# A change to a kernel

A Trainium2 kernel in raw Bass. Each change is traced through the code before it is run; then its result is given, and at the end why.

## The inputs

From the reference program:

~~~python
D_MODEL = 1024
BATCH = 1
SEQ = 256
DEPTH = 2
CTX_LEN = 256
GRID_W = 64
N_HEADS = 8
N_KV_HEADS = 2
HEAD_DIM = 64
ATTN_W = N_HEADS * HEAD_DIM
KV_W = N_KV_HEADS * HEAD_DIM
CONV_W = D_MODEL - ATTN_W
MIX_W = ATTN_W + CONV_W
IN_W = ATTN_W + 2 * KV_W + 2 * CONV_W
CONV_K = 31
D_FF = 2816
N_EXPERTS = 8
TOP_K = 2
Q_BLOCK = 128
ROPE_THETA = 10000.0
EPS = 1e-6
kernel_name = "hybrid_attn_conformer_moe_prefix_dit"
_drawn_inputs = setup_inputs
def setup_inputs(seed: int = 0) -> dict:
    key = jax.random.key(seed)
    ks = jax.random.split(key, 32)
    f32 = jnp.float32
    n_dense = (DEPTH + 1) // 2
    n_moe = DEPTH // 2
    def nrm(k, shape, scale):
        return jax.random.normal(k, shape, f32) * scale
    return dict(
        x=nrm(ks[0], (BATCH, SEQ, D_MODEL), 1.0),
        c=nrm(ks[1], (BATCH, D_MODEL), 1.0),
        ctx=nrm(ks[2], (BATCH, CTX_LEN, D_MODEL), 1.0),
        c_ctx=nrm(ks[3], (D_MODEL,), 1.0),
        w_ada=nrm(ks[4], (DEPTH, D_MODEL, 6 * D_MODEL), D_MODEL ** -0.5),
        b_ada=nrm(ks[5], (DEPTH, 6 * D_MODEL), 0.01),
        norm1_g=1.0 + nrm(ks[6], (DEPTH, D_MODEL), 0.01),
        w_in=nrm(ks[7], (DEPTH, D_MODEL, IN_W), D_MODEL ** -0.5),
        q_norm_g=1.0 + nrm(ks[8], (DEPTH, HEAD_DIM), 0.01),
        k_norm_g=1.0 + nrm(ks[9], (DEPTH, HEAD_DIM), 0.01),
        dw_w=nrm(ks[10], (DEPTH, CONV_K, CONV_W), CONV_K ** -0.5),
        dw_b=nrm(ks[11], (DEPTH, CONV_W), 0.01),
        conv_ln_g=1.0 + nrm(ks[12], (DEPTH, CONV_W), 0.01),
        conv_ln_b=nrm(ks[13], (DEPTH, CONV_W), 0.01),
        w_out=nrm(ks[14], (DEPTH, MIX_W, D_MODEL), MIX_W ** -0.5),
        norm2_g=1.0 + nrm(ks[15], (DEPTH, D_MODEL), 0.01),
        ffn_w1=nrm(ks[16], (n_dense, D_MODEL, D_FF), D_MODEL ** -0.5),
        ffn_w3=nrm(ks[17], (n_dense, D_MODEL, D_FF), D_MODEL ** -0.5),
        ffn_w2=nrm(ks[18], (n_dense, D_FF, D_MODEL), D_FF ** -0.5),
        router_w=nrm(ks[19], (n_moe, D_MODEL, N_EXPERTS), D_MODEL ** -0.5),
        router_b=nrm(ks[20], (n_moe, N_EXPERTS), 0.01),
        exp_w1=nrm(ks[21], (n_moe, N_EXPERTS, D_MODEL, D_FF), D_MODEL ** -0.5),
        exp_w3=nrm(ks[22], (n_moe, N_EXPERTS, D_MODEL, D_FF), D_MODEL ** -0.5),
        exp_w2=nrm(ks[23], (n_moe, N_EXPERTS, D_FF, D_MODEL), D_FF ** -0.5),
        final_g=1.0 + nrm(ks[24], (D_MODEL,), 0.01),
    )
def setup_inputs(seed=0):
    import zlib
    import numpy as np
    out = dict(_drawn_inputs(seed))
    spreads = {}
    factors = {'norm1_g': 8.0,
     'q_norm_g': 8.0,
     'k_norm_g': 8.0,
     'dw_b': 8.0,
     'conv_ln_g': 4.259,
     'conv_ln_b': 5.171,
     'router_b': 30.343,
     'final_g': 32.361,
     'norm2_g': 3.202}
    for name, (base, spread) in spreads.items():
        noise = np.random.default_rng([zlib.crc32(name.encode()), seed]).standard_normal(out[name].shape)
        drawn = base * np.exp(spread * noise) if base else spread * noise
        out[name] = __import__('jax').numpy.asarray(drawn.astype(out[name].dtype))
    for name, factor in factors.items():
        out[name] = (out[name] * factor).astype(out[name].dtype)
    return out
~~~

## The kernel

This version passes the check below. Parts that the changes do not touch are left out, as marked.

~~~python
from contextlib import ExitStack
import concourse.bass as bass
from concourse import mybir
ALU = mybir.AluOpType
ACT = mybir.ActivationFunctionType
F32 = mybir.dt.float32
F32R = mybir.dt.float32r
AX = mybir.AxisListType.X
P = 128
D = 1024
KT = D // P
S = 256
TT = 2 * S
HD = 64
NQ = 512
NC = 4
# ... lines 17 to 21 left out
NE = 8
EPS = 1e-6
BLOCK = 32
BLOCKS = 3
C = BLOCK * BLOCKS
# ... lines 27 to 43 left out
MOD_TURNS = [(0, 0), (0, 1), (0, 2), (1, 1), (1, 2), (1, 0)]
# ... lines 45 to 53 left out
UNITS_HELD = len(RING_AT)
CH = 3
# ... lines 56 to 64 stand in the diff
    return OFF[0] + s * SLOT + third * UNIT
def unit_numbers():
    h, y, n = {}, {}, 0
    for g in range(NG + 1):
# ... lines 69 to 73 left out
        if g:
            for u in range(ROW_UNITS[(g - 1) % CH]):
                y[g - 1, u] = n
# ... lines 77 to 82 stand in the diff
COS = SEL + len(CONSTS) * P
# ... lines 84 to 90 stand in the diff
            return ctx.enter_context(nc.sbuf_tensor(name, [rows, cols], F32))
        def sem(name):
# ... lines 93 to 100 left out
        xT = sb("xT", KT * TT)
# ... lines 102 to 105 left out
        scr = sb("scratch", 8192)
        scr_r = view("scratch_halves", 8192, scr_base, 0)
        con_base = nc.sbuf_base
        con = sb("constants", NCONST)
# ... lines 110 to 114 left out
        mod = sb("modulation", 2 * 96)
        gain = sb("norm_gain", 4 * 16)
# ... lines 117 to 123 stand in the diff
        small = sb("mask_of_token", 2 * NE)
        eps = sb("eps", 1)
        spare = sb("spare", 8)
        row_at = ctx.enter_context(nc.sbuf_tensor("row_of_choice", [P, 4], mybir.dt.uint32))
        rows_kept = nc.dram_tensor("expert_rows", [(NE - 1) * C, D], F32, kind="Internal").ap()
        most = ctx.enter_context(nc.sbuf_tensor("most_tokens_of_an_expert", [P, 1], mybir.dt.int32))
        bank = [ctx.enter_context(nc.psum_tensor(f"bank{i}", [P, 512], F32)) for i in range(8)]
        xv = xT[:, :].rearrange("p (c t) -> p c t", c=KT)
        hv = hT[:, :].rearrange("p (c t) -> p c t", c=KT)
# ... lines 133 to 136 left out
        ident = const("ident")
# ... lines 138 to 156 left out
        held = nc.alloc_sbuf_tensor_at("gathered", [P, 3 * 2048], F32, offset=xT_base + 4 * 2048)
        rows_01, rows_2 = scr[:, 4096:4608], scr[:, 4608:5120]
        act_01, act_2 = scr[:, 5120:5632], scr[0:2 * BLOCK, 5632:6144]
# ... lines 160 to 175 stand in the diff
            return turned_at[g == NG - 1]
        def sums(g, b):
            return bank[3 * (g % 2) + b]
# ... lines 179 to 211 left out
        tok_mm, tok_ready, lg_mm, dm_ready, ed_ready, mask_ready, pos_mm, pos_ready = (
# ... lines 213 to 215 left out
        unit_done, h_done = sem("unit_done"), sem("h_done")
        sel_ready, tok_rest, gather_mm, gathered, row_mm, row_copied = (
            sem(n) for n in ["sel_ready", "tok_rest", "gather_mm", "gathered", "row_mm", "row_copied"])
        a_silu, a_tok, a_mm, a_t01, a_t2 = (sem(n) for n in ["a_silu", "a_tok", "a_mm", "a_t01", "a_t2"])
        y_shift, yt_ready, scatter_mm, scatter_added = (
            sem(n) for n in ["y_shift", "yt_ready", "scatter_mm", "scatter_added"])
        row_kept, row_index, row_back, row_added = (
            sem(n) for n in ["row_kept", "row_index", "row_back", "row_added"])
# ... lines 224 to 233 left out
        most_ready = sem("most_ready")
# ... lines 235 to 238 left out
        def slot(n, k, w, at=0, halves=False):
# ... lines 240 to 299 left out
        last = {}
        for n, (parts, free) in enumerate(fills):
# ... lines 302 to 371 left out
        def tap_order(l):
            if l == 0:
                order = [0] * 15 + [0, 1] * 15 + [1, 2] * 15 + [2, 3] * 15 + [3] * 15
            else:
                order = [1] * 20 + [1, 2] * 7 + [2] * 3 + [2, 3] * 20 + [3] * 10
            done, steps = [0] * NC, []
            before = {}
# ... lines 379 to 388 left out
        def fill_of(turn, i, r):
# ... lines 390 to 403 stand in the diff
            eng.wait_ge(most_ready, 1)
            n = eng.value_load(most[0:1, 0:1], min_val=0, max_val=S)
# ... lines 406 to 415 left out
        def _(sp):
            sp.dma_start(xtok[:, 0:2, :], t["x"][0].rearrange("(n p) d -> p n d", p=P)).then_inc(x_in, 16)
            sp.dma_start(xtok[:, 2:4, :], t["ctx"][0].rearrange("(n p) d -> p n d", p=P)).then_inc(ctx_in, 16)
            for n, (parts, free) in enumerate(fills):
# ... lines 420 to 423 left out
                if n == F[0]["qkv"]:
                    sp.dma_start(con[:, FIRST:], t["constants"][:, FIRST:]).then_inc(rest_in, 16)
                if n == F[0]["wo"][1]:
                    sp.dma_start(rw[:, :].rearrange("p (k e) -> p k e", k=KT),
                                 t["router_w"][0].rearrange("(k p) e -> p k e", p=P)).then_inc(vec_in, 16)
                    sp.dma_start(rb[:, :], t["router_b"][0:1, :].to_broadcast([P, NE])).then_inc(vec_in, 16)
            def load(v, dst, src):
                if v >= UNITS_HELD:
                    sp.wait_ge(unit_done, v - UNITS_HELD + 1)
                elif v < 7:
                    sp.wait_ge(mx_mm, 2 * IN_TILES)
                else:
# ... lines 436 to 455 stand in the diff
                        second(g - 1)
                second(NG - 1)
            def rows_stored(r, last):
                if last:
                    for n in range(2):
                        for half in range(2):
                            sp.wait_ge(outn, 2 * n + half + 1)
# ... lines 463 to 467 left out
        def _(pe):
# ... lines 469 to 539 left out
            for l in range(2):
                m = L[l]
                ns = len(segs[l])
                TQ = ns * S
# ... lines 544 to 881 left out
            def gather_first(r, i_):
# ... lines 883 to 886 left out
                ps = bank[FIRST_FILL_BANK[i_]]
                for c in range(2):
                    k = 2 * i_ + c
# ... lines 890 to 896 stand in the diff
                pe.wait_ge(sel_ready, SELECTS * r + turn + 1)
# ... lines 898 to 904 stand in the diff
                half, n = divmod(pr, 2)
# ... lines 906 to 908 left out
            def gate_rows():
                for half in range(2):
                    for c in range(4):
                        i = mm(bank[3][HD * half:HD * half + HD, c * P:(c + 1) * P],
                               mods[1][:, 40 + 4 * half + c, 0:1].to_broadcast([P, HD]), ident, start=True, stop=True)
                i.then_inc(row_mm, 1)
# ... lines 915 to 944 stand in the diff
                    v3, v1 = UNITS * r + H_UNIT[g, p, 0], UNITS * r + H_UNIT[g, p, 1]
                    w3, w1 = unit(v3, 2 * cw), unit(v1, 2 * cw)
                    landed_unit(v3)
# ... lines 948 to 963 stand in the diff
                    cw = chunk_width(g)
                    at01, at2 = turned(g)
                    v = UNITS * r + Y_UNIT[g, u]
# ... lines 967 to 975 stand in the diff
                        return divmod(tile, cw // P)
                    for i_ in range(2):
                        a, q = at(2 * u + i_)
                        for half in range(2):
                            for b in range(2):
                                c0 = q * P + b * HD + a * BLOCK
# ... lines 982 to 988 stand in the diff
                                    c0 = q2 * HD + a2 * BLOCK
                                    quarter = slice((2 * half + i2) * BLOCK, (2 * half + i2 + 1) * BLOCK)
                                    mm(bank[7][quarter, :], at2[:, c0:c0 + BLOCK], w2[:, i2, half * 512:(half + 1) * 512],
# ... lines 992 to 1009 stand in the diff
                        pe.wait_ge(gathered, FILLS * (r + 1))
                    for p in range(KT // 2):
                        if g == 0:
                            pe.wait_ge(gathered, fill_of(0, p + 1, r))
                        pair(g, p)
                        if g and p == 0:
                            turn(g - 1)
# ... lines 1017 to 1035 stand in the diff
                        for u in range(ROW_UNITS[(g - 1) % CH]):
                            if g == NG - 1 and u == 2:
                                turn(g)
                            second_unit(g - 1, u)
# ... lines 1040 to 1046 stand in the diff
        @block.gpsimd
# ... lines 1048 to 1054 stand in the diff
                                            ).then_inc(row_back, 16)
            rounds(pool, rows_fetched, lambda r, last: None)
        @block.scalar
        def _(act):
            act.dma_start(con[:, 0:FIRST], t["constants"][:, 0:FIRST]).then_inc(const_in, 16)
# ... lines 1060 to 1095 left out
            def modulation_rows(l, b):
                turn = MOD_TURNS.index((l, b))
# ... lines 1098 to 1172 left out
            for l in range(2):
                m = L[l]
                ns = len(segs[l])
                TQ = ns * S
# ... lines 1177 to 1374 left out
            f(lgT, bank[4][0:NE, 0:S], ACT.Copy).then_inc(lg_ready, 1)
            for b in range(4):
                act.wait_ge(tok_mm, b + 1)
                f(h2_hi[:, b % 2, (b // 2) * 512:(b // 2 + 1) * 512], bank[b][:, :], ACT.Copy).then_inc(tok_ready, 1)
# ... lines 1379 to 1422 stand in the diff
                if r:
                    act.wait_ge(row_added, 4 * r)
                    act.wait_ge(scatter_mm, 4 * r)
                for i_ in range(4):
# ... lines 1427 to 1443 stand in the diff
                if last:
# ... lines 1445 to 1460 left out
        def _(dve):
            chain = [0]
            def link(ins):
                chain[0] += 1
                ins.then_inc(dve_chain, 1)
                dve.wait_ge(dve_chain, chain[0])
            ts, tt, stt = dve.tensor_scalar, dve.tensor_tensor, dve.scalar_tensor_tensor
# ... lines 1468 to 1518 left out
            for l in range(2):
                m = L[l]
                ns = len(segs[l])
                TQ = ns * S
# ... lines 1523 to 1758 left out
            def both(a):
                return a.rearrange("p (v e) -> p v e", v=1).to_broadcast([P, 2, NE])
            lg, r1, s1, lg2, r2, s2, t1 = (rt[:, 16 * i:16 * i + 16].rearrange("p (n e) -> p n e", n=2)
                                           for i in range(7))
            m1, q1, m2, q2, dm, ed, den, g1, g2 = (per_token(i) for i in range(9))
# ... lines 1764 to 1783 left out
            def rows_rest_of(b):
                dve.wait_ge(tok_ready, b + 1)
                n, half = b % 2, b // 2
                tt(h2_lo[n][half], bank[b][:, :], h2_hi[:, n, half * 512:(half + 1) * 512].bitcast(F32),
                   ALU.subtract).then_inc(tok_rest, 1)
            rows_rest_of(0)
            dve.wait_ge(pos_mm, 1)
            tt(pv.rearrange("p e n -> p n e"), counts, lg2, ALU.add).then_inc(pos_ready, 1)
            dve.wait_ge(pos_ready, 1)
            def gates():
# ... lines 1794 to 1796 left out
                link(tt(g2, ed, g1, ALU.mult))
# ... lines 1798 to 1838 stand in the diff
                link(tt(share, rt[:, 126:130], taken, ALU.mult))
            def choice_added(r, i):
# ... lines 1841 to 1848 left out
                row = scr[:, 2048 + n * D:2048 + (n + 1) * D]
                stt(out=row, in0=chosen[i], scalar=share[:, i:i + 1], in1=row,
                    op0=ALU.mult, op1=ALU.add).then_inc(row_added, 1)
            def add(r, i_):
                n, half = divmod(i_, 2)
# ... lines 1854 to 1863 stand in the diff
                    elif turn == 1:
                        dve.wait_ge(*((gather_mm, fill_of(2, KT, r - 1)) if r else (row_mm, 4)))
                    elif turn == 2:
                        dve.wait_ge(gather_mm, fill_of(1, KT, r))
# ... lines 1868 to 1893 stand in the diff
                        half, n = divmod(pr, 2)
# ... lines 1895 to 1897 left out
                    dve.tensor_copy(gate_b, bank[3][:, :]).then_inc(row_copied, 1)
                select(0)
# ... lines 1900 to 1917 stand in the diff
                    elif g == 16:
                        select_last()
                    elif g == NG - 1:
# ... lines 1921 to 1927 stand in the diff
                    add(r, i_)
                if last:
                    def sum_of_squares(n):
                        dve.wait_ge(sqf, 2 * n + 2)
                        tt(att[:, 4 + n:5 + n], att[:, 2 * n:2 * n + 1], att[:, 2 * n + 1:2 * n + 2],
                           ALU.add).then_inc(sumf, 1)
                    def inverse(n):
                        dve.wait_ge(rootf, n + 1)
                        dve.reciprocal(att[:, 8 + n:9 + n], att[:, 6 + n:7 + n]).then_inc(invf, 1)
                    def rows_normalised(n):
                        dve.wait_ge(invf, n + 1)
                        for half in range(2):
                            row = ftok[:, n, half, :]
# ... lines 1941 to 1951 left out
def tables():
# ... lines 1953 to 1969 left out
    cols = [np.asarray(i[:, None] % 32 == np.arange(SEL)[None, :], np.float32)]
    cols += [np.asarray(m[n], np.float32) for n in CONSTS]
# ... lines 1972 to 1977 stand in the diff
        "exp_w1", "exp_w3", "exp_w2", "final_g"]
# ... lines 1979 to 1993 left out
~~~

## The check

Each version is built for the chip and then run in the instruction-level simulator with its race detector on. The run must end, and the outputs must be finite and agree with the reference within bounds. A version can fail by a data race, a semaphore race, a deadlock, NaN or inf, wrong values, a read of memory that it has not written, or a refusal by the build. The simulator fills memory that was never written with NaN and refuses most reads of bytes that still belong to an earlier tile. The race detector takes semaphore waits and drains, with what follows from them, as order. Queue order serves between TensorE's matmuls and transposes, except in the row-tile case below; on another engine it does not order a compute instruction's write after an earlier compute instruction's read, whatever the distance. It also counts as data races, when nothing orders them, two engines on one PSUM bank and 32-partition quadrant, reads included; two matmuls from different row tiles of one tiling mode into one bank and quadrant; and two Pool instructions in which different Q7 cores both read or both write the same 16 partitions, the cores being counted from each operand's start partition. A wait on an engine's compute instruction covers its earlier compute instructions. Most reads of SBUF or PSUM bytes last written under another tensor's name are refused, padding included.

## Change 1, to the kernel above

~~~diff
--- before.py
+++ after.py
@@ -56,9 +56,14 @@
 WIDTH = [1024, 1024, 768]
 NG = NE * CH
 ROW_UNITS = [w // 256 for w in WIDTH]
+SMALL = [1, 3, 5, 7]
+LARGE = [i for i in range(NE) if i not in SMALL]
+RANK_OF_POSITION = [0] + [1 + (SMALL + LARGE[1:]).index(i) for i in range(1, NE)]
+BLOCKS_OF = [2 if i in SMALL else BLOCKS for i in range(NE)]
+BLOCK_ORDER = [[1, 0] if i in SMALL else [0, 1, 2] for i in range(NE)]
 SELECTS = 4
-PLACE = [3, 4, 5, 6, 7, 1, 2, 0]
-GATHERS = [(0, 1), (2, 3, 4), (7, 5, 6)]
+PLACE = [3, 4, 5, 6, 1, 2, 3, 0]
+GATHERS = [(0,), (1, 2, 3), (7, 4, 5, 6)]
 FILLS = 4 + KT + KT + 1
 def unit_at(v):
     s, third = RING_AT[v % UNITS_HELD]
@@ -77,6 +82,13 @@
                 n += 1
     return h, y, n
 H_UNIT, Y_UNIT, UNITS = unit_numbers()
+def slots(i):
+    return BLOCK * BLOCKS_OF[i]
+def before(i, r, small, large):
+    each = [small if p in SMALL else large for p in range(NE)]
+    return r * sum(each) + sum(each[:i])
+def before_group(g, r, small, large):
+    return before(g // CH, r, CH * small, CH * large) + (g % CH) * (small if g // CH in SMALL else large)
 CONSTS = ["ident", "mean_d", "mean_head", "mean_conv", "rot", "halves", "before", "ones"]
 SEL = 8
 FIRST = SEL + 2 * P
@@ -84,7 +96,11 @@
 SIN = COS + S
 IOTA = SIN + S
 REV = IOTA + ROUNDS * C
-NCONST = REV + NE
+KEY = REV + NE
+RANK = KEY + NE
+CAP = RANK + NE
+LINE = CAP + NE
+NCONST = LINE + NE
 def backbone(nc, t, out):
     with ExitStack() as ctx:
         def sb(name, cols, rows=P):
@@ -117,7 +133,9 @@
         silu_c = sb("silu_c", 2 * KT + 32)
         rw = sb("router_w", KT * NE)
         rb = sb("router_b", NE)
+        att_base = nc.sbuf_base
         att = sb("softmax_stats", 4 * 32)
+        expert_at = nc.alloc_sbuf_tensor_at("expert_of_position", [P, NE], mybir.dt.int32, offset=att_base + 4 * 100)
         rt = sb("router_state", 2 * 80)
         posm = sb("slot_of_token", 2 * NE)
         comb = sb("gate_of_token", 2 * NE)
@@ -160,16 +178,18 @@
         turned_at = [(scr[:, 6144:6656], scr[:, 6656:6912]), (held[:, 5376:5888], held[:, 5888:6144])]
         gate_b = scr[:, 6912:7424]
         chosen = [held[:, 768 + i * D:768 + (i + 1) * D] for i in range(4)]
-        to_token = held[:, 4864:5376].rearrange("p (n v t) -> p n v t", n=2, v=2)
+        to_token = held[:, 4864:5120].rearrange("p (n t) -> p n t", n=2)
         xT_r = view("xT_halves", KT * TT, xT_base, 0)
-        sel_first = [xT_r[:, n * TT + S:n * TT + S + 2 * C] for n in range(2)]
-        sel_later = [xT_r[:, (2 + n) * TT:(2 + n) * TT + 3 * C] for n in range(2)]
-        sel_last = [xT[:, n * TT:n * TT + 2 * P] for n in range(2)]
+        sel_first = [xT_r[:, n * TT + S:n * TT + S + C] for n in range(2)]
+        sel_later = [xT_r[:, (2 + n) * TT:(2 + n) * TT + 4 * C] for n in range(2)]
+        sel_last = [xT[:, n * TT:n * TT + P] for n in range(2)]
         def unit(v, n):
             return ring[:, unit_at(v):unit_at(v) + 2 * n].rearrange("p (k n) -> p k n", k=2)
         def gathered_block(e, k, b):
             at = PLACE[e] * KT * C + k * C + b * BLOCK
             return held[:, at:at + BLOCK]
+        def act_rows(b):
+            return [act_01[0:HD, :], act_01[HD:P, :], act_2][b]
         def chunk_width(g):
             return WIDTH[g % CH] // 2
         def turned(g):
@@ -390,14 +410,20 @@
             return FILLS * r + [0, 4, 4 + KT][turn] + i
         def fills_at(g, spot):
             e, j = divmod(g, CH)
-            if e not in (1, 4):
-                return []
-            first = 3 * j + (0 if spot == 0 else 1)
-            return [(e // 3 + 1, i) for i in range(first, min(first + (1 if spot == 0 else 2), KT))]
+            return [(e // 2 + 1, 4 * (j - 1) + spot)] if e in (0, 2) and j else []
+        def fill_sums(g, spot):
+            return sums(g - 1, 2 - spot % 2)
         FIRST_FILL_BANK = [7, 6, 5, 3]
         SCATTER_BANK = [0, 1, 2, 5]
+        def kept_before(i, r):
+            each = [32 if p in SMALL else 64 for p in range(NE - 1)]
+            return r * sum(each) + sum(each[:i])
         pv = posm[:, 0:2 * NE].rearrange("p (e n) -> p e n", n=2)
         cv = comb[:, 0:2 * NE].rearrange("p (e n) -> p e n", n=2)
+        placed, gate_last = (att[:, a:a + n].rearrange("p (e n) -> p e n", n=2) for a, n in ((16, 2 * NE), (32, 2)))
+        of_position = scr[:, 7424:7488].rearrange("p (i e) -> p i e", e=NE)
+        parts = scr[:, 7488:7616]
+        key, rank, held_by, at_position, over, slots_by, line_by = (att[:, 40 + i * NE:48 + i * NE] for i in range(7))
         def rounds(eng, body, end):
             assert ROUNDS == 3
             body(0)
@@ -436,20 +462,26 @@
                     sp.wait_ge(L[1]["wo_mm"], 4 if v < 11 else KT)
                 sp.dma_start(dst, src).then_inc(unit_in[v % UNITS_HELD], 16)
             def expert_weights(r):
+                expert = {}
+                def of_expert(name, e):
+                    return t[name][0, e] if e == 0 else t[name][0, bass.ds(expert[e], 1)].rearrange("a k n -> (a k) n")
                 def first(g):
                     e, j = divmod(g, CH)
                     w = WIDTH[j]
+                    if e and j == 0:
+                        sp.wait_ge(most_ready, 1)
+                        expert[e] = sp.value_load(expert_at[0:1, e:e + 1], min_val=0, max_val=NE - 1)
                     for p in range(KT // 2):
                         for m, name in enumerate(["exp_w3", "exp_w1"]):
                             v = UNITS * r + H_UNIT[g, p, m]
-                            load(v, unit(v, w), t[name][0, e].rearrange("(k p) n -> p k n", p=P)[
+                            load(v, unit(v, w), of_expert(name, e).rearrange("(k p) n -> p k n", p=P)[
                                 :, 2 * p:2 * p + 2, j * 1024:j * 1024 + w])
                 def second(g):
                     e, j = divmod(g, CH)
                     for u in range(ROW_UNITS[j]):
                         v = UNITS * r + Y_UNIT[g, u]
                         f0 = j * 1024 + u * 256
-                        load(v, unit(v, D), t["exp_w2"][0, e][f0:f0 + 256, :].rearrange("(q p) n -> p q n", p=P))
+                        load(v, unit(v, D), of_expert("exp_w2", e)[f0:f0 + 256, :].rearrange("(q p) n -> p q n", p=P))
                 for g in range(NG):
                     first(g)
                     if g:
@@ -890,7 +922,7 @@
                     for v in range(2):
                         for n in range(2):
                             rows_ = h2_lo[n][k // 4][:, (k % 4) * P:(k % 4 + 1) * P] if v else h2_hi[:, n, k * P:(k + 1) * P]
-                            i = mm(ps[:, c * 2 * C:(c + 1) * 2 * C], rows_, sel_first[n],
+                            i = mm(ps[:, c * C:(c + 1) * C], rows_, sel_first[n],
                                    start=(v == 0 and n == 0), stop=(v == 1 and n == 1))
                 i.then_inc(gather_mm, 1)
             def gather_later(r, turn, k, ps):
@@ -898,7 +930,8 @@
                 for v in range(2):
                     for n in range(2):
                         rows_ = h2_lo[n][k // 4][:, (k % 4) * P:(k % 4 + 1) * P] if v else h2_hi[:, n, k * P:(k + 1) * P]
-                        i = mm(ps[:, 0:3 * C], rows_, sel_later[n],
+                        cols = C * len(GATHERS[turn])
+                        i = mm(ps[:, 0:cols], rows_, sel_later[n][:, 0:cols],
                                start=(v == 0 and n == 0), stop=(v == 1 and n == 1))
                 i.then_inc(gather_mm, 1)
             def residual_rows(pr):
@@ -915,30 +948,26 @@
             def slots_of_tokens(r, ps):
                 pe.wait_ge(sel_ready, SELECTS * r + 4)
                 for n in range(2):
-                    for v in range(2):
-                        at = (2 * n + v) * P
-                        i = pe.transpose(ps[:, at:at + P], sel_last[n][:, v * P:(v + 1) * P], ident)
+                    i = pe.transpose(ps[:, n * P:(n + 1) * P], sel_last[n], ident)
                 i.then_inc(gather_mm, 1)
             def scatter(n):
-                for v, rows_ in ((0, rows_01), (1, rows_2)):
-                    for half in range(2):
-                        part = slice(HD * half, HD * half + HD)
-                        i = mm(bank[SCATTER_BANK[2 * n + half]][:, :], to_token[part, n, v, :], rows_[part, :],
-                               start=(v == 0), stop=(v == 1))
-                        if v == 1:
-                            i.then_inc(scatter_mm, 1)
+                for half in range(2):
+                    part = slice(HD * half, HD * half + HD)
+                    mm(bank[SCATTER_BANK[2 * n + half]][:, :], to_token[part, n, :], rows_01[part, :],
+                       start=True, stop=True).then_inc(scatter_mm, 1)
             def experts(r):
                 def turn(g):
                     s01, s2 = sums(g, 0), sums(g, 1)
                     nq = chunk_width(g) // P
-                    pe.wait_ge(a_tok, 3 * (NG * r + g) + 2)
+                    pe.wait_ge(a_tok, before_group(g, r, 2, 3) + 2)
                     for q in range(nq):
                         i = pe.transpose(s01[:, q * P:(q + 1) * P], act_01[:, q * P:(q + 1) * P], ident)
                     i.then_inc(a_mm, 1)
-                    pe.wait_ge(a_tok, 3 * (NG * r + g) + 3)
-                    for q in range(nq):
-                        i = pe.transpose(s2[:, q * HD:(q + 1) * HD], act_2[:, q * P:(q + 1) * P], ident[0:HD, 0:HD])
-                    i.then_inc(a_mm, 1)
+                    if g // CH not in SMALL:
+                        pe.wait_ge(a_tok, before_group(g, r, 2, 3) + 3)
+                        for q in range(nq):
+                            i = pe.transpose(s2[:, q * HD:(q + 1) * HD], act_2[:, q * P:(q + 1) * P], ident[0:HD, 0:HD])
+                        i.then_inc(a_mm, 1)
                 def pair(g, p):
                     e = g // CH
                     cw = chunk_width(g)
@@ -948,16 +977,17 @@
                     landed_unit(v1)
                     for kk in range(2):
                         k = 2 * p + kk
-                        for b in range(BLOCKS):
+                        for b in BLOCK_ORDER[e]:
                             ps = sums(g, b)
+                            last = b == BLOCK_ORDER[e][-1]
                             for job in range(4):
                                 w = w1 if (job < 2) == (b == 1) else w3
                                 a = job % 2
                                 i = mm(ps[BLOCK * job:BLOCK * (job + 1), 0:cw], gathered_block(e, k, b),
                                        w[:, kk, a * cw:(a + 1) * cw], start=(k == 0), stop=(k == KT - 1))
-                                if kk == 1 and b == BLOCKS - 1 and a == 1:
+                                if kk == 1 and last and a == 1:
                                     i.then_inc(unit_done, 1)
-                            if k == KT - 1 and b < BLOCKS - 1:
+                            if k == KT - 1 and not last:
                                 i.then_inc(h_done, 1)
                 def second_unit(g, u):
                     e, j = divmod(g, CH)
@@ -967,9 +997,10 @@
                     w2 = unit(v, D)
                     if u == 0:
                         pe.wait_ge(a_t01, NG * r + g + 1)
-                        pe.wait_ge(a_t2, NG * r + g + 1)
+                        if e not in SMALL:
+                            pe.wait_ge(a_t2, before_group(g, r, 0, 1) + 1)
                         if j == 0 and NE * r + e:
-                            pe.wait_ge(yt_ready, 2 * (NE * r + e))
+                            pe.wait_ge(yt_ready, before(e, r, 1, 2))
                     landed_unit(v)
                     first, last = j == 0 and u == 0, j == CH - 1 and u == ROW_UNITS[j] - 1
                     def at(tile):
@@ -982,7 +1013,7 @@
                                 quarter = slice((2 * half + b) * BLOCK, (2 * half + b + 1) * BLOCK)
                                 i = mm(bank[6][quarter, :], at01[:, c0:c0 + BLOCK], w2[:, i_, half * 512:(half + 1) * 512],
                                        start=(first and i_ == 0), stop=(last and i_ == 1))
-                        if i_ == 0:
+                        if i_ == 0 and e not in SMALL:
                             for half in range(2):
                                 for i2 in range(2):
                                     a2, q2 = at(2 * u + i2)
@@ -992,18 +1023,16 @@
                                        start=first, stop=last)
                     i.then_inc(unit_done, 1)
                 if r:
-                    pe.wait_ge(yt_ready, 2 * NE * r)
+                    pe.wait_ge(yt_ready, before(0, r, 1, 2))
                     pe.wait_ge(scatter_added, 4 * r)
                 for i_ in range(4):
                     gather_first(r, i_)
                 for g in range(NG):
                     e, j = divmod(g, CH)
-                    if j == 0 and e == 2:
-                        pe.wait_ge(gathered, fill_of(1, KT, r))
-                    elif j == 0 and e == 5:
-                        pe.wait_ge(gathered, fill_of(2, KT, r))
-                    elif e in (1, 4) and j:
-                        pe.wait_ge(gathered, fill_of(e // 3 + 1, 3 * j, r))
+                    if e in (0, 2) and j == 2:
+                        pe.wait_ge(gathered, fill_of(e // 2 + 1, 4, r))
+                    if e in (1, 3) and j == 0:
+                        pe.wait_ge(gathered, fill_of(e // 2 + 1, KT, r))
                     if g == 1 and r == 0:
                         pe.wait_ge(row_copied, 5)
                     if g == NG - 1:
@@ -1017,19 +1046,16 @@
                         if g + r == 0 and p == 1:
                             pe.wait_ge(L[1]["x1"], KT)
                             pe.wait_ge(gathered, 4)
-                            pe.wait_ge(most_ready, 1)
+                            pe.wait_ge(pos_ready, 2)
                             for pr in range(4):
                                 residual_rows(pr)
                             gate_rows()
-                        if p in (0, 2):
-                            for turn_, k in fills_at(g, p):
-                                slot_ = 2 if p == 0 or k % 3 == 2 else 1
-                                if p:
-                                    if slot_ == 1:
-                                        pe.wait_ge(a_t2, NG * r + g)
-                                    else:
-                                        pe.wait_ge(gathered, fill_of(turn_, k - 1, r))
-                                gather_later(r, turn_, k, sums(g - 1, slot_))
+                        for turn_, k in fills_at(g, p):
+                            if p == 1 and (g - 1) // CH not in SMALL:
+                                pe.wait_ge(a_t2, before_group(g - 1, r, 0, 1) + 1)
+                            if p >= 2:
+                                pe.wait_ge(gathered, fill_of(turn_, k - 1, r))
+                            gather_later(r, turn_, k, fill_sums(g, p))
                         if g == NG - 2 and p == 2:
                             slots_of_tokens(r, sums(g - 1, 2))
                     if g:
@@ -1040,7 +1066,7 @@
                 for u in range(ROW_UNITS[CH - 1]):
                     second_unit(NG - 1, u)
             def last_scatter(r, last):
-                pe.wait_ge(yt_ready, 2 * NE * r + 2 * NE)
+                pe.wait_ge(yt_ready, before(0, r + 1, 1, 2))
                 for n in range(2):
                     scatter(n)
             rounds(pe, experts, last_scatter)
@@ -1048,7 +1074,7 @@
         def _(pool):
             def rows_fetched(r):
                 pool.wait_ge(row_index, r + 1)
-                pool.wait_ge(row_kept, 64 * (NE - 1) * (r + 1))
+                pool.wait_ge(row_kept, kept_before(NE - 1, r))
                 for i in range(4):
                     pool.indirect_dma_start(chosen[i], None, rows_kept[:, :],
                                             bass.IndirectOffsetOnAxis(ap=row_at[:, i:i + 1], axis=0)
@@ -1379,44 +1405,43 @@
             act.wait_ge(dm_ready, 1)
             f(rt[:, 122:124], rt[:, 120:122], ACT.Exp).then_inc(ed_ready, 1)
             def rows_kept_of(e, r):
-                done = 2 * (NE * r + e)
                 if r:
                     act.wait_ge(row_back, 64 * r)
-                for z, (rows_, b, n) in enumerate([(rows_01, 0, HD), (rows_2, 2, BLOCK)]):
-                    act.wait_ge(yt_ready, done + z + 1)
+                for z, (rows_, b, n) in enumerate([(rows_01, 0, HD), (rows_2, 2, BLOCK)][:BLOCKS_OF[e] - 1]):
+                    act.wait_ge(yt_ready, before(e, r, 1, 2) + z + 1)
                     for half in range(2):
                         act.dma_start(rows_kept[e * C + b * BLOCK:e * C + b * BLOCK + n, half * 512:(half + 1) * 512],
                                       rows_[HD * half:HD * half + n, :]).then_inc(row_kept, 16)
             def experts(r):
                 def gathered_first(i_):
                     act.wait_ge(gather_mm, fill_of(0, i_ + 1, r))
-                    to = held[:, 3 * KT * C:5 * KT * C].rearrange("p (b k t) -> p k b t", b=2, k=KT)
-                    f(to[:, 2 * i_:2 * i_ + 2, :, :],
-                      bank[FIRST_FILL_BANK[i_]][:, 0:4 * C].rearrange("p (k b t) -> p k b t", k=2, b=2),
-                      ACT.Copy).then_inc(gathered, 1)
+                    at = (PLACE[0] * KT + 2 * i_) * C
+                    f(held[:, at:at + 2 * C], bank[FIRST_FILL_BANK[i_]][:, 0:2 * C], ACT.Copy).then_inc(gathered, 1)
                 def gathered_later(turn, k, ps):
                     act.wait_ge(gather_mm, fill_of(turn, k + 1, r))
                     at = PLACE[GATHERS[turn][0]] * KT * C
-                    to = held[:, at:at + 3 * KT * C].rearrange("p (b k t) -> p b k t", b=3, k=KT)
-                    f(to[:, :, k, :], ps[:, 0:3 * C].rearrange("p (b t) -> p b t", b=3), ACT.Copy).then_inc(gathered, 1)
+                    n = len(GATHERS[turn])
+                    to = held[:, at:at + n * KT * C].rearrange("p (b k t) -> p b k t", b=n, k=KT)
+                    f(to[:, :, k, :], ps[:, 0:n * C].rearrange("p (b t) -> p b t", b=n), ACT.Copy).then_inc(gathered, 1)
                 def gated(g):
                     cw = chunk_width(g)
-                    act.wait_ge(a_mm, 2 * (NG * r + g))
-                    for b, dst in enumerate([act_01[0:HD, 0:cw], act_01[HD:P, 0:cw], act_2[:, 0:cw]]):
-                        if b < 2:
-                            act.wait_ge(h_done, 2 * (NG * r + g) + b + 1)
+                    e = g // CH
+                    act.wait_ge(a_mm, before_group(g, r, 1, 2))
+                    for n, b in enumerate(BLOCK_ORDER[e]):
+                        if n < BLOCKS_OF[e] - 1:
+                            act.wait_ge(h_done, before_group(g, r, 1, 2) + n + 1)
                         else:
                             act.wait_ge(unit_done, UNITS * r + H_UNIT[g, KT // 2 - 1, 1] + 1)
                         part = slice(0, HD) if b == 1 else slice(HD, P)
-                        f(dst, sums(g, b)[part, 0:cw], ACT.Silu).then_inc(a_silu, 1)
+                        f(act_rows(b)[:, 0:cw], sums(g, b)[part, 0:cw], ACT.Silu).then_inc(a_silu, 1)
                 def first_turned(g):
                     cw = chunk_width(g)
-                    act.wait_ge(a_mm, 2 * (NG * r + g) + 1)
+                    act.wait_ge(a_mm, before_group(g, r, 1, 2) + 1)
                     f(turned(g)[0][:, 0:cw], sums(g, 0)[:, 0:cw], ACT.Copy).then_inc(a_t01, 1)
                 def rows_shifted(e):
                     act.wait_ge(unit_done, UNITS * r + Y_UNIT[CH * e + CH - 1, ROW_UNITS[CH - 1] - 1] + 1)
                     if (NE - 1) * r + e:
-                        act.wait_ge(row_kept, 64 * ((NE - 1) * r + e))
+                        act.wait_ge(row_kept, kept_before(e, r))
                     for half in range(2):
                         f(rows_2[HD * half:HD * half + BLOCK, :],
                           bank[7][HD * half + BLOCK:HD * half + HD, :], ACT.Copy).then_inc(y_shift, 1)
@@ -1427,17 +1452,18 @@
                     gathered_first(i_)
                 for g in range(NG):
                     e, j = divmod(g, CH)
-                    if e and j == 1:
+                    if e and j == 1 and e - 1 not in SMALL:
                         rows_shifted(e - 1)
                     if g:
                         first_turned(g - 1)
                     if e and j == 1:
                         rows_kept_of(e - 1, r)
-                    for turn_, k in fills_at(g, 0) + fills_at(g, 2):
-                        gathered_later(turn_, k, sums(g - 1, 1 if k % 3 == 1 else 2))
+                    for p in range(KT // 2):
+                        for turn_, k in fills_at(g, p):
+                            gathered_later(turn_, k, fill_sums(g, p))
                     if g == NG - 2:
                         act.wait_ge(gather_mm, FILLS * (r + 1))
-                        f(held[:, 4864:5376], sums(g - 1, 2)[:, :], ACT.Copy).then_inc(gathered, 1)
+                        f(held[:, 4864:5120], sums(g - 1, 2)[:, 0:2 * P], ACT.Copy).then_inc(gathered, 1)
                     gated(g)
                 first_turned(NG - 1)
             def last_rows(r, last):
@@ -1798,41 +1824,80 @@
                 link(tt(t1, s1, spread(g1), ALU.mult))
                 link(tt(r2, s2, spread(g2), ALU.mult))
                 tt(cv.rearrange("p e n -> p n e"), r2, t1, ALU.add).then_inc(gate_ready, 1)
-            def fullest():
+            def across(a, n):
+                return a.rearrange("p (v e) -> p v e", v=1).to_broadcast([P, n, NE])
+            def down(a):
+                return a.rearrange("p (i v) -> p i v", v=1).to_broadcast([P, NE, NE])
+            def counted():
                 dve.wait_ge(pos_mm, 2)
-                link(dve.reduce_max(den[:, 0:1], bank[4][:, 0:NE], AX))
-                dve.tensor_copy(most[:, :], den[:, 0:1]).then_inc(most_ready, 1)
+                dve.tensor_copy(held_by, bank[4][:, 0:NE]).then_inc(pos_ready, 1)
+            def by_position(dst, of_expert):
+                square = parts[:, 0:NE * NE].rearrange("p (i e) -> p i e", e=NE)
+                link(tt(square, of_position, across(of_expert, NE), ALU.mult))
+                return dve.reduce_sum(dst, square, AX)
+            def by_expert(dst, of_place):
+                square = parts[:, 0:NE * NE].rearrange("p (e i) -> p e i", i=NE)
+                link(tt(square, of_position.rearrange("p i e -> p e i"), across(of_place, NE), ALU.mult))
+                return dve.reduce_sum(dst, square, AX)
+            def ranked():
+                dve.wait_ge(pos_ready, 2)
+                square = parts[:, 0:NE * NE].rearrange("p (i e) -> p i e", e=NE)
+                link(stt(out=key, in0=held_by, scalar=float(NE), in1=con[:, KEY:KEY + NE], op0=ALU.mult, op1=ALU.add))
+                link(tt(square, across(key, NE), down(key), ALU.is_lt))
+                link(dve.reduce_sum(rank, square, AX))
+                link(tt(of_position, across(rank, NE), down(con[:, RANK:RANK + NE]), ALU.is_equal))
+                for n in range(2):
+                    link(tt(square, of_position, across(pv[:, :, n], NE), ALU.mult))
+                    link(dve.reduce_sum(placed[:, :, n], square, AX))
+                link(by_position(at_position, con[:, IOTA:IOTA + NE]))
+                dve.tensor_copy(expert_at[:, :], at_position)
+                link(by_position(over, held_by))
+                link(tt(over, over, con[:, CAP:CAP + NE], ALU.subtract))
+                link(dve.reduce_max(den[:, 0:1], over, AX))
+                ts(most[:, :], den[:, 0:1], float(C), None, ALU.add).then_inc(most_ready, 1)
+            def places_of_experts():
+                link(by_expert(slots_by, con[:, CAP:CAP + NE]))
+                link(by_expert(line_by, con[:, LINE:LINE + NE]))
+                for n in range(2):
+                    last = parts[:, 0:NE]
+                    link(tt(last, of_position[:, NE - 1, :], cv[:, :, n], ALU.mult))
+                    link(dve.reduce_sum(gate_last[:, 0, n:n + 1], last, AX))
             def rows_scaled(e, r):
                 dve.wait_ge(unit_done, UNITS * r + Y_UNIT[CH * e + CH - 1, ROW_UNITS[CH - 1] - 1] + 1)
                 if (NE - 1) * r + e:
-                    dve.wait_ge(row_kept, 64 * ((NE - 1) * r + e))
+                    dve.wait_ge(row_kept, kept_before(e, r))
                 if e == 0 and r:
                     dve.wait_ge(scatter_mm, 4 * r)
                 tt(rows_01, bank[6][:, :], gate_b, ALU.mult).then_inc(yt_ready, 1)
-                if e == NE - 1:
-                    tt(rows_2, bank[7][:, :], gate_b, ALU.mult).then_inc(yt_ready, 1)
-                else:
+                if e not in SMALL:
                     for half in range(2):
                         part = slice(HD * half, HD * half + BLOCK)
-                        dve.wait_ge(y_shift, 2 * ((NE - 1) * r + e) + half + 1)
+                        dve.wait_ge(y_shift, before(e, r, 0, 2) + half + 1)
                         link(tt(rows_2[part, :], bank[7][part, :], rows_2[part, :], ALU.add))
                         i = tt(rows_2[part, :], rows_2[part, :], gate_b[part, :], ALU.mult)
                     i.then_inc(yt_ready, 1)
             at_slot, line, taken, share = (rt[:, 96 + 4 * i:100 + 4 * i] for i in range(4))
+            room = att[:, 96:100]
             def two(a):
                 return a.rearrange("p (v n) -> p v n", v=2)
             def rows_found(r):
                 tmp = rt[:, 0:32].rearrange("p (v n e) -> p v n e", v=2, n=2)
-                order = pv.rearrange("p e n -> p n e")
-                turn_of = rt[:, 114:122].rearrange("p (v w) -> p v w", w=4)[:, :, 0:2]
-                tt(tmp[:, 0, :, :], s1, order, ALU.mult)
-                link(tt(tmp[:, 1, :, :], s2, order, ALU.mult))
-                link(dve.reduce_max(at_slot, rt[:, 0:32].rearrange("p (v e) -> p v e", e=NE), AX))
-                link(stt(out=two(line), in0=turn_of, scalar=float(-C), in1=two(at_slot), op0=ALU.mult, op1=ALU.add))
-                link(ts(two(taken), turn_of, 1.5, None, ALU.is_ge))
-                link(stt(out=taken, in0=at_slot, scalar=float(r * C), in1=taken, op0=ALU.is_ge, op1=ALU.mult))
-                link(stt(out=taken, in0=at_slot, scalar=float(r * C + C), in1=taken, op0=ALU.is_lt, op1=ALU.mult))
-                link(stt(out=line, in0=line, scalar=float(NE * C - r * C), in1=taken, op0=ALU.add, op1=ALU.mult))
+                each = rt[:, 0:32].rearrange("p (v e) -> p v e", e=NE)
+                def of_choice(dst, of_expert):
+                    tt(tmp[:, 0, :, :], s1, of_expert, ALU.mult)
+                    link(tt(tmp[:, 1, :, :], s2, of_expert, ALU.mult))
+                    link(dve.reduce_sum(dst, each, AX))
+                of_choice(at_slot, pv.rearrange("p e n -> p n e"))
+                of_choice(room, both(slots_by))
+                of_choice(line, both(line_by))
+                link(ts(taken, line, float((NE - 1) * C), None, ALU.is_lt))
+                if r:
+                    link(stt(out=at_slot, in0=room, scalar=float(-r), in1=at_slot, op0=ALU.mult, op1=ALU.add))
+                    link(stt(out=taken, in0=at_slot, scalar=0.0, in1=taken, op0=ALU.is_ge, op1=ALU.mult))
+                link(tt(room, at_slot, room, ALU.is_lt))
+                link(tt(taken, taken, room, ALU.mult))
+                link(tt(line, line, at_slot, ALU.add))
+                link(tt(line, line, taken, ALU.mult))
                 if r:
                     dve.wait_ge(row_back, 64 * r)
                 dve.tensor_copy(row_at[:, :], line).then_inc(row_index, 1)
@@ -1854,10 +1919,12 @@
                 dve.wait_ge(scatter_mm, 4 * r + i_ + 1)
                 dve.wait_ge(row_added, 4 * (r + 1))
                 dst = ftok[:, n, half, :]
-                stt(out=dst, in0=bank[SCATTER_BANK[i_]][:, :], scalar=cv[:, NE - 1, n:n + 1], in1=dst,
+                stt(out=dst, in0=bank[SCATTER_BANK[i_]][:, :], scalar=gate_last[:, 0, n:n + 1], in1=dst,
                     op0=ALU.mult, op1=ALU.add).then_inc(scatter_added, 1)
             def experts(r):
-                iota = con[:, IOTA + r * C:IOTA + (r + 1) * C]
+                def iota(i, n):
+                    at = IOTA + r * slots(i)
+                    return con[:, at:at + n]
                 def select(turn):
                     if turn == 0 and r:
                         dve.wait_ge(gather_mm, fill_of(0, 4, r - 1))
@@ -1868,26 +1935,27 @@
                     for n in range(2):
                         to = (sel_later if turn else sel_first)[n]
                         for i_, e in enumerate(GATHERS[turn]):
-                            i = ts(to[:, i_ * C:(i_ + 1) * C], iota, pv[:, e, n:n + 1], None, ALU.is_equal)
+                            at = (placed if turn else pv)[:, e, n:n + 1]
+                            i = ts(to[:, i_ * C:(i_ + 1) * C], iota(e, C), at, None, ALU.is_equal)
                     i.then_inc(sel_ready, 1)
                 def select_last():
                     if r:
                         dve.wait_ge(gather_mm, FILLS * r)
                     for n in range(2):
-                        for v, (a, b) in enumerate([(0, HD), (HD, C)]):
-                            to = sel_last[n][:, v * P:(v + 1) * P].rearrange("p (c t) -> p c t", t=b - a)
-                            slots = iota[:, a:b].rearrange("p (c t) -> p c t", c=1).to_broadcast([P, P // (b - a), b - a])
-                            i = ts(to, slots, pv[:, NE - 1, n:n + 1], None, ALU.is_equal)
+                        to = sel_last[n].rearrange("p (c t) -> p c t", t=HD)
+                        slots_ = iota(NE - 1, HD).rearrange("p (c t) -> p c t", c=1).to_broadcast([P, 2, HD])
+                        i = ts(to, slots_, placed[:, NE - 1, n:n + 1], None, ALU.is_equal)
                     i.then_inc(sel_ready, 1)
                 def gated(g):
                     cw = chunk_width(g)
-                    for b, dst in enumerate([act_01[0:HD, 0:cw], act_01[HD:P, 0:cw], act_2[:, 0:cw]]):
-                        dve.wait_ge(a_silu, 3 * (NG * r + g) + b + 1)
+                    for n, b in enumerate(BLOCK_ORDER[g // CH]):
+                        dve.wait_ge(a_silu, before_group(g, r, 2, 3) + n + 1)
                         part = slice(HD, P) if b == 1 else slice(0, HD)
+                        dst = act_rows(b)[:, 0:cw]
                         tt(dst, dst, sums(g, b)[part, 0:cw], ALU.mult).then_inc(a_tok, 1)
                 def second_turned(g):
                     cw = chunk_width(g)
-                    dve.wait_ge(a_mm, 2 * (NG * r + g) + 2)
+                    dve.wait_ge(a_mm, before_group(g, r, 1, 2) + 2)
                     dve.tensor_copy(turned(g)[1][:, 0:cw // 2], sums(g, 1)[:, 0:cw // 2]).then_inc(a_t2, 1)
                 def rows_copied():
                     for pr in range(4):
@@ -1900,18 +1968,20 @@
                 if r == 0:
                     for b in range(1, 4):
                         rows_rest_of(b)
+                    counted()
                     gates()
-                    fullest()
+                    ranked()
                     rows_copied()
+                select(1)
+                if r == 0:
+                    places_of_experts()
                 for g in range(NG):
                     e, j = divmod(g, CH)
                     if e and j == 1:
                         rows_scaled(e - 1, r)
-                    if g:
+                    if g and (g - 1) // CH not in SMALL:
                         second_turned(g - 1)
-                    if g == 1:
-                        select(1)
-                    elif g == 6:
+                    if g == 5:
                         select(2)
                     elif g == 8:
                         rows_found(r)
@@ -1921,7 +1991,6 @@
                         for i_ in range(4):
                             choice_added(r, i_)
                     gated(g)
-                second_turned(NG - 1)
             def last_rows(r, last):
                 rows_scaled(NE - 1, r)
                 for i_ in range(4):
@@ -1972,6 +2041,9 @@
     cols += [np.cos(ang).T[pair].astype(np.float32), np.sin(ang).T[pair].astype(np.float32)]
     cols += [np.broadcast_to(np.arange(ROUNDS * C, dtype=np.float32), (P, ROUNDS * C)),
              np.broadcast_to(np.arange(NE, 0, -1, dtype=np.float32), (P, NE))]
+    for row in (np.where(np.arange(NE) == 0, -4096, np.arange(NE)), RANK_OF_POSITION,
+                [slots(i) for i in range(NE)], C * np.arange(NE)):
+        cols.append(np.broadcast_to(np.asarray(row, np.float32), (P, NE)))
     return np.ascontiguousarray(np.concatenate(cols, axis=1), dtype=np.float32)
 _INS = ["x", "c", "ctx", "c_ctx", "w_ada", "b_ada", "norm1_g", "w_in", "q_norm_g", "k_norm_g", "dw_w", "dw_b",
         "conv_ln_g", "conv_ln_b", "w_out", "norm2_g", "ffn_w1", "ffn_w3", "ffn_w2", "router_w", "router_b",
~~~

### Trace

1. Hunks in order.
- Constants: SMALL/LARGE positions, RANK_OF_POSITION, BLOCK_ORDER, PLACE, GATHERS. `slots`, `before` and `before_group` count per position; `con` gains KEY, RANK, CAP, LINE.
- Buffers: `expert_at` laid over `att` columns 100..107; `to_token` halves to 256 columns; `sel_first` C, `sel_later` 4C, `sel_last` P columns. `of_position`, `parts` in `scr` 7424..7616; statistics in `att` 16..100.
- SP: loads expert numbers and addresses weights by them.
- PE: new fills, fewer blocks, transposes and scatters. Pool: `kept_before`.
- ACT and DVE: matching counts, the ranking, and a new `rows_found`.

2. Does the ranking place every expert once? `key = 8*count + KEY` with KEY -4096 for expert 0. Its count is at most 256, so its key is at most -2048 and its rank 0. The others differ through `+ e`, so ranks are distinct. `tt(square, across(key, NE), down(key), ALU.is_lt)` summed over the last axis gives the number of smaller keys. SMALL+LARGE[1:] is [1,3,5,7,2,4,6], so ranks 1 to 4 land on positions 1,3,5,7. `of_position[i,e]` is a permutation. `by_expert` transposes it and sums over positions. Both directions agree.

3. Are the rounds enough? `most` = max(count - cap) + 96. A small position covers 64, 128, 192 slots in one, two, three rounds; a large one 96, 192, 288. There are three rounds at most, so a small position holding more than 192 tokens would be lost. It would need the fourth smallest of experts 1..7 to exceed 192, hence four experts holding at least 772 of the 512 choices. That is impossible. The maximum excess is at least (512-640)/8 = -16, so `most` is at least 80, and at most 256: inside `min_val=0, max_val=S`.

4. Ordering of the new DVE reads. `counted` waits `pos_mm` 2 and increments `pos_ready` to 2; `ranked` waits for it. Each later result that `ranked` itself reads is under `link`. `expert_at` is copied without a link, but `most_ready` comes from a later DVE instruction and a wait on it covers the copy; SP has `sp.wait_ge(most_ready, 1)` first. Bytes 400..431 of `att` are then written and read under `expert_at`. `cv` is written unlinked in `gates`, yet the links of `ranked` cover it before `places_of_experts`. The Trainium skill's VectorE page says the DRAIN does not make a same-engine read-after-write safe; here semaphore waits do.

5. Overlaps in `att`: placed 16..32, gate_last 32..34, seven eights 40..96, room 96..100, expert_at 100..108, final statistics 0..10. Disjoint. Other uses of `scr` 7424..7616 are left out; `gate_b` ends at 7424.

6. PE previously waited `most_ready` before residual and gate rows so that bank 4 had been read. Now it waits `pos_ready` 2, set by the only new read of bank 4. Does DVE block this? `counted` precedes `rows_copied`, and its inputs do not need those rows. `select(1)` follows `rows_copied`; its `row_mm` 4 comes from g=0, and PE needs `sel_ready` 2 only at g=1.

7. Fills: turn 1 at g=1 (k 0..3) and g=2 (k 4..7); turn 2 at g=7 and 8. Banks of `sums(g-1)`: 2,1,2,1. At g=1, p=0 uses bank 2 after `turn(0)`, which waits a_tok 3, so block 2 is read. p=1 uses bank 1 after `a_t2` reaches 1. p=2 waits gathered 4+1, freeing bank 2; p=3 waits 6, freeing bank 1. At g=2 the banks 0..2 are rewritten: `e in (0, 2) and j == 2` waits fill 4. At g=3 fill 8 is awaited; g=8 and g=9 are alike. Widths 288 and 384 fit one bank. ACT serves the same order before `gated(g)`, and PE issues all four fills without needing `gated(g)`: no cycle.

8. `held`: place 3 has expert 0, 4..6 positions 1..3, then 0..3 positions 7,4,5,6. Turn 2 overwrites place 3 at expert 2, after expert 0's matmuls on PE. `chosen` covers 768..4864 and is fetched after seven positions are kept; position 7 sits at 0..768. `to_token` 4864..5120 lies in the finished place 6. The final `turned` at 5376 lies in unused place 7. In later rounds ACT waits `row_added` and `scatter_mm` before refilling.

9. Counts by hand. Small group: a_silu/a_tok 2, a_mm 1, h_done 1, a_t2 0. Large: 3, 2, 2, 1. At g=3 `before_group` gives a_mm 6, matching three large groups; at g=6 it gives 9. Round totals: yt_ready 12, used by `before(0, r + 1, 1, 2)`; row_kept through position 6: 4*64+3*32 = 352, matching four or two DMAs of 16. y_shift: 2 per large. gathered: 4+8+8+1 = 21 = FILLS.

10. Block order [1,0]: does ring release stay in order? With last block 0, job 1 is w3 and job 3 is w1, both incrementing `unit_done` in unit order; block 1 raises `h_done`, which ACT awaits at n=0. ACT and DVE use the same order.

11. Last position: 64 slots, duplicated over two 64-partition halves by `sel_last`; the transpose yields [128, tokens], two of them in 256 columns of bank 5, idle since g=19, whose reads `turn(19)` awaited. Scatter halves use separate banks 0,1,2,5. `gathered` 21 is awaited at g=23 before them. Removing `second_turned(NG - 1)` matches the absent second transpose.

12. `rows_found`: a token on position 7 has line 672 and is excluded; otherwise slot < room selects a stored row. A rejected choice takes row 0, which is written. Unwritten rows 64..95 of small positions are never indexed.

13. Could legality fail? Dynamic `bass.ds` on DRAM and seven register loads per round run on SP; the register limit is not stated. Names such as `before` could be shadowed in left-out lines; none printed does so in the places of use.

14. Nothing followed to a failure. The riskiest access is SP's `value_load` of `expert_at`, closed by `sp.wait_ge(most_ready, 1)`; next are the fills in banks 1 and 2, closed by the `a_t2` and `gathered` waits. The forecast is a pass, the residue being builder limits and hidden uses of `scr`.

Verdict before the run: it passes the check (chance of passing: 82 in 100).

### Result

The version was refused by the build.

~~~text
AssertionError: SBUF tensor expert_of_position_57 offset=228304 not aligned to 32
  line 2063, in kernel: backbone(nc, t, out)
  line 138, in backbone: expert_at = nc.alloc_sbuf_tensor_at("expert_of_position", [P, NE], mybir.dt.int32, offset=att_base + 4 * 100)
~~~

## Trying a fix

The build refuses `expert_of_position` because its start, 228304, is not a multiple of 32. The line that places it computes `att_base + 4 * 100`, so `att_base` is 228304 - 400 = 227904, which is 32 * 7122 and aligned. The 400 bytes leave a remainder of 16. The trace checked that columns 100..108 were disjoint from the others, not where they start; change 1 brought this allocation in. A repair can supply an offset inside `att` that is a multiple of 32 bytes, hence a column that is a multiple of 8, with eight free columns. Column 96 belongs to `room`, and 40..96 to the seven rows of ranking data. Column 104 gives 416 bytes and ends at 112 of 128, clear of every printed slice. No other placed tensor is new in the diff.

~~~diff
--- before.py
+++ after.py
@@ -136,5 +136,5 @@
         att_base = nc.sbuf_base
         att = sb("softmax_stats", 4 * 32)
-        expert_at = nc.alloc_sbuf_tensor_at("expert_of_position", [P, NE], mybir.dt.int32, offset=att_base + 4 * 100)
+        expert_at = nc.alloc_sbuf_tensor_at("expert_of_position", [P, NE], mybir.dt.int32, offset=att_base + 4 * 104)
         rt = sb("router_state", 2 * 80)
         posm = sb("slot_of_token", 2 * NE)
~~~

The start becomes 227904 + 416 = 228320 = 32 * 7135, and the 32 bytes stay inside `att`. No space is added, and `room` keeps its columns. The new risk is a left-out use of columns 108..112, which is unlikely after the attention. The larger one is what the early refusal hid: the `bass.ds` weight addresses, the registers of seven `value_load` calls, left-out uses of `scratch`, and the many new counts. The trace found those counts consistent, so a pass is favoured. Chance of passing: 72 in 100.

The patched version was refused by the build.

~~~text
AssertionError: ran out of SBUF while allocating tensor most_tokens_of_an_expert (dt.int32[128, 1]); need 4B, have 16B (base=229328, top=229344)
  line 2063, in kernel: backbone(nc, t, out)
  line 147, in backbone: most = ctx.enter_context(nc.sbuf_tensor("most_tokens_of_an_expert", [P, 1], mybir.dt.int32))
~~~

### A second try, on top of the first

The first fault is gone: the build now passes `expert_at` and stops at a space shortage that it hid. `most_tokens_of_an_expert` needs 4 bytes; base is 229328 and top 229344. Tensors start on multiples of 32, as the first message shows, so the next start is 229344, the top itself. From `att_base` 227904 the printed sizes, with `eps` padded to 32, reach `row_at` at 229312, whose 16 bytes end at 229328. Change 1 adds KEY, RANK, CAP and LINE, 4 * 8 columns or 128 bytes, to `con`; without them the base was 229200. A repair can free one start or place the tensor in space already allocated. `att` is already allocated and its columns 112..128 have no printed use, so `most` is placed at byte 448, a multiple of 32, behind `expert_at`. The constants stay as the change needs them.

~~~diff
--- before.py
+++ after.py
@@ -145,5 +145,5 @@
         row_at = ctx.enter_context(nc.sbuf_tensor("row_of_choice", [P, 4], mybir.dt.uint32))
         rows_kept = nc.dram_tensor("expert_rows", [(NE - 1) * C, D], F32, kind="Internal").ap()
-        most = ctx.enter_context(nc.sbuf_tensor("most_tokens_of_an_expert", [P, 1], mybir.dt.int32))
+        most = nc.alloc_sbuf_tensor_at("most_tokens_of_an_expert", [P, 1], mybir.dt.int32, offset=att_base + 4 * 112)
         bank = [ctx.enter_context(nc.psum_tensor(f"bank{i}", [P, 512], F32)) for i in range(8)]
         xv = xT[:, :].rearrange("p (c t) -> p c t", c=KT)
~~~

`most` starts at 227904 + 448 = 228352 = 32 * 7136, four bytes inside `att`, and takes no new space, so the stack ends at 229328. Its write and reads keep their name and the `most_ready` order. If a left-out line allocates another tensor after it, the build runs out again; a left-out use of column 112 after the write of `most`, or unordered with it, would clash. The `bass.ds` addresses, the registers and the counts have still not been run, which keeps the forecast moderate. Chance of passing: 68 in 100.

The patched version passed the check.

The run confirms both placements for the build and the check; the patched version was not run on a chip. The patch cures both refusals, adds no wait and gives up no part of the change. That no left-out use of columns 104 to 112 of `att` clashes was a guess, which the check did not contradict. The first message shows the multiple of 32 only for a tensor placed by hand; that the other tensors start likewise, as the second try says, is an inference from the base, the top and the printed sizes.

## Why change 1 failed

Two allocation rules decide the case; the first message states one, and the other is read from the numbers of the second. A tensor placed by `alloc_sbuf_tensor_at` as here, with no more than name, shape, type and offset given, must start at a multiple of 32 bytes. The Trainium skill's SBUF page asks of an operand only that it start at a multiple of its element size, so the build is the stricter one here.

The second rule is of space: a tensor of a few bytes still takes an aligned start, and it must fit below the top. The message has 16 bytes left for a need of 4 and still refuses, which fits a next start of 229344, the top itself. Before the change `con` was four rows of `NE` columns shorter, which left room for `most`. Nothing was placed inside `att` at an offset that had to be chosen.

On a chip. The build refuses this version, so no program exists and nothing reaches a chip.

The trace in hindsight. Step 5 went wrong by omission. Step 4 asked who writes the bytes of `expert_at` and when, and its answer holds; step 5 checked the columns for overlap and stopped there. It took it for granted that any free column of `att` may start a placed tensor. Step 14 then forecast a pass and left builder limits as a residue, which is where the version failed. The printed placement of `held` at `xT_base + 4 * 2048` adds 8192, a multiple of 32, and was there for comparison.

Step 1 listed the four new constants and no step added up their bytes. The printed code does not give the space left at the end of SBUF, so the growth could be counted but the shortage could not be proven by reading. Step 13 spoke of `bass.ds` and registers; in the legality of the build, space and alignment were missing.

The failing version stopped in allocation, so its event counts were not tested. The patched version ran with them and passed, and with the `bass.ds` addresses and the register loads that step 13 doubted.

To carry over. When a change places a tensor by hand with `alloc_sbuf_tensor_at`, reduce its byte offset modulo 32 as well as checking overlap and element alignment, and when it widens a table such as `con`, add up the bytes against the space left, each small tensor counted with its aligned start.
